# A change to a kernel

A Trainium2 kernel in raw Bass. Each change is traced through the code before it is run; then its result is given, and at the end why.

## The inputs

From the reference program:

~~~python
D_MODEL = 1024
BATCH = 1
SEQ = 2048
DEPTH = 1
CHUNK = 64
Q_BLOCK = 128
MLA_HEADS = 8
MLA_NOPE = 64
MLA_ROPE = 32
MLA_V = 64
MLA_Q_RANK = 256
MLA_KV_RANK = 128
ROPE_THETA = 10000.0
D_MLA = MLA_HEADS * MLA_V
HG_HEADS = 4
HG_DK = 128
HG_DV = 128
D_HG = HG_HEADS * HG_DV
D_MIX = D_MLA + D_HG
IN_SIZES = (MLA_Q_RANK, MLA_KV_RANK, MLA_ROPE, HG_HEADS * HG_DK, HG_HEADS * HG_DV, HG_HEADS * HG_DK, HG_HEADS * HG_DV)
IN_COLS = sum(IN_SIZES)
N_GROUPS = 4
EXPERTS_PER_GROUP = 8
N_EXPERTS = N_GROUPS * EXPERTS_PER_GROUP
TOP_K = 2
D_EXPERT = 512
MOE_BLOCK = 128
RMS_EPS = 1e-6
LN_EPS = 1e-5
ALPHA = (2.0 * DEPTH) ** 0.25
BETA = (8.0 * DEPTH) ** -0.25
kernel_name = "hybrid_mla_hgrn2_hiermoe_deepnorm"
~~~

The reference program's inputs, by name, type and shape:

~~~text
x: float32 [1, 2048, 1024]
positions: int32 [1, 2048]
w_in: float32 [1, 1024, 2464]
q_norm_g: float32 [1, 256]
w_uq: float32 [1, 256, 768]
kv_norm_g: float32 [1, 128]
w_ukv: float32 [1, 128, 1024]
mla_out_g: float32 [1, 512]
hg_lb_logits: float32 [2, 512]
hg_norm_g: float32 [1, 128]
w_out: float32 [1, 1024, 1024]
ln1_g: float32 [1, 1024]
ln1_b: float32 [1, 1024]
w_router_group: float32 [1, 1024, 4]
b_router_group: float32 [1, 4]
w_router_expert: float32 [1, 1024, 32]
b_router_expert: float32 [1, 32]
w1: float32 [1, 32, 1024, 512]
w3: float32 [1, 32, 1024, 512]
w2: float32 [1, 32, 512, 1024]
ln2_g: float32 [1, 1024]
ln2_b: float32 [1, 1024]
~~~

## The kernel

This version passes the check below. Parts that the changes do not touch are left out, as marked.

~~~python
from contextlib import ExitStack
import numpy as np
import concourse.bass as bass
from concourse import mybir
F32 = mybir.dt.float32
I32 = mybir.dt.int32
U32 = mybir.dt.uint32
F32R = mybir.dt.float32r
ALU = mybir.AluOpType
ACT = mybir.ActivationFunctionType
AX = mybir.AxisListType.X
P = 128
SEQ, DM = 2048, 1024
KT = DM // P
Q_RANK, KV_RANK, ROPE = 256, 128, 32
NOPE, VD, HEADS = 64, 64, 8
# ... lines 17 to 21 left out
NT = SEQ // P
# ... lines 23 to 28 left out
NBP = NB + 3
# ... lines 30 to 45 left out
LATE = 4
# ... lines 47 to 54 left out
        self.op, self.cell, self.sem = op, cell, sem
# ... lines 56 to 114 left out
def phase_a(nc, t, d):
    with ExitStack() as ctx:
        sb = lambda name, shape, dt=F32: ctx.enter_context(nc.sbuf_tensor(name, shape, dt))
        sems = []
        def sem(name):
            sems.append(nc.alloc_semaphore(name))
            return sems[-1]
# ... lines 122 to 168 left out
        w_loaded = t["w_in_loaded"]
# ... lines 170 to 181 left out
        with nc.Block() as block:
            @block.sync
            def _(sp):
# ... lines 185 to 216 left out
                sp.dma_start(pos_i, d["positions"].broadcast_to([P, SEQ])).then_inc(pos_loaded, 16)
                sp.wait_ge(xT_stored, 32 * (NS - 1))
                sp.wait_ge(g_done, 2 * NS)
                for j in range(1, NS):
                    if j > 1:
                        sp.wait_ge(c_done, 2 * j - 2)
                    with sp.Fori(0, 2) as half:
                        at = bass.ds(half * (KT // 2), KT // 2)
                        for n, x in enumerate((xh, xl)):
# ... lines 226 to 230 left out
            def _(pe):
# ... lines 232 to 240 left out
                def project(out, w, cols, x, k):
                    pe.matmul(out, wh[w][:, k, cols], xh[x][:, k, :], start=(k == 0), stop=False)
                    pe.matmul(out, wh[w][:, k, cols], xl[x][:, k, :], start=False, stop=False)
                    return pe.matmul(out, wl[w][:, k, cols], xh[x][:, k, :], start=False, stop=(k == KT - 1))
                def project_rows(b, i, w):
                    at = slice(i * P, (i + 1) * P)
# ... lines 247 to 251 left out
                def project_four(pair, starts, x, done, lo, hi):
                    for step in range(lo, hi):
                        h, part = divmod(step, 4)
                        for k in range(part * KT // 4, (part + 1) * KT // 4):
                            ins = project(pair[h // 2][:, h % 2 * SPAN:(h % 2 + 1) * SPAN], "f", slice(starts[h], starts[h] + P), x, k)
# ... lines 257 to 278 left out
                def span(m, last):
# ... lines 280 to 288 left out
                    for h in range(HG):
                        for k in range(KT):
                            ins = project(U[2 + h // 2][:, h % 2 * SPAN:(h % 2 + 1) * SPAN], "q", slice(h * P, (h + 1) * P), 0, k)
# ... lines 292 to 329 left out
                    def update(i):
                        for h in range(HG):
                            for j in range(P // C):
                                rows = slice(j * C, (j + 1) * C)
# ... lines 334 to 363 left out
                def sums(j):
# ... lines 365 to 367 left out
                    for n, (lo, hi) in enumerate(((0, 1), (1, 3))):
# ... lines 369 to 386 left out
            def _(act):
                def x_part(l, x, banks):
                    for n in range(4):
                        act.wait_ge(x_turned, l * 4 + 1 + n)
                        nc.scalar.copy(xh[x][:, 2 * n:2 * n + 2, :], banks[n][:].rearrange("p (k n) -> p k n", k=2)).then_inc(xh_ready, 1)
                def split_half(w, k, n):
                    nc.scalar.copy(wh[w][:, k:k + KT // 2, 0:n], wl[w][:, k:k + KT // 2, 0:n].bitcast(F32)).then_inc(w_hi, 1)
                def split_w(part, w, n):
                    act.wait_ge(w_loaded[part], 32)
# ... lines 396 to 404 left out
                act.wait_ge(w_loaded[0], 32)
                split_half("f", 0, D_HG)
                x_part(0, 0, X)
                act.wait_ge(w_loaded[5], 32)
# ... lines 409 to 411 left out
                for part, w in list(enumerate("fiqg"))[1:]:
# ... lines 413 to 418 left out
                def span(m, last):
# ... lines 420 to 453 left out
                    for i in range(2):
                        act.wait_ge(k_turned, m * 2 + 1 + i)
                        nc.scalar.copy(kt[:, i], heads(U[2 + i])).then_inc(kt_ready, 1)
# ... lines 457 to 465 left out
                def raws(j):
# ... lines 467 to 471 left out
                    for n in range(2):
                        b = first[:, n * SPAN:(n + 1) * SPAN]
                        nc.scalar.copy(raw(j, n), b).then_inc(c_raw, 1)
                        nc.scalar.square(csq[:, j % 2, n, :], b).then_inc(c_sq, 1)
                    act.wait_ge(c_done, 2 * j + 2)
                    nc.scalar.copy(raw(j, 2), second[:, 0:SPAN]).then_inc(c_raw, 1)
                    nc.scalar.square(csq[:, j % 2, 2, :], second[:, 0:SPAN]).then_inc(c_sq, 1)
                    nc.scalar.copy(t["krp"][0:64, j * SPAN:(j + 1) * SPAN], second[0:64, SPAN:2 * SPAN]).then_inc(kr_ready, 1)
                def roots(j):
# ... lines 481 to 483 left out
                    for n, rank in enumerate((KV_RANK, Q_RANK)):
# ... lines 485 to 489 left out
                for j in range(1, NS):
                    if j == NS - 1:
                        act.wait_ge(angles, 10)
                        nc.scalar.activation(t["trig"][:], ang[:], ACT.Sin).then_inc(sines, 1)
# ... lines 494 to 501 left out
            def _(v):
                def x_part(l, x, banks):
                    for n in range(4):
                        v.wait_ge(xh_ready, l * 4 + 1 + n)
                        v.tensor_tensor(xl[x][:, 2 * n:2 * n + 2, :], banks[n][:].rearrange("p (k n) -> p k n", k=2),
                                        xh[x][:, 2 * n:2 * n + 2, :].bitcast(F32), ALU.subtract).then_inc(xl_ready, 1)
                def split_half(part, w, k, n):
                    v.wait_ge(w_hi, part * 2 + 1 + k // (KT // 2))
                    lo = wl[w][:, k:k + KT // 2, 0:n]
                    v.tensor_tensor(lo, lo.bitcast(F32), wh[w][:, k:k + KT // 2, 0:n].bitcast(F32), ALU.subtract).then_inc(w_lo, 1)
# ... lines 512 to 523 left out
                step(v.tensor_tensor(lbl[:, 0, :], lbl[:, 0, :], lbm[:], ALU.subtract))
                step(v.tensor_tensor(lbl[:, 1, :], lbl[:, 1, :], lbm[:], ALU.subtract))
# ... lines 526 to 534 left out
                for part, w in list(enumerate("fiqg"))[1:]:
# ... lines 536 to 538 left out
                def span(m, last):
# ... lines 540 to 568 left out
                    v.tensor_tensor(lmx[:, :, 1:NC + 1], b4[:, :, :, C - 1], b4[:, :, :, C // 2 - 1], ALU.subtract).then_inc(carry, 1)
# ... lines 570 to 577 left out
                    v.tensor_tensor(bc, bc, mid, ALU.subtract).then_inc(centred, 1)
# ... lines 579 to 614 left out
                def normalise(j):
# ... lines 616 to 619 left out
                    at = slice(j * SPAN, (j + 1) * SPAN)
# ... lines 621 to 632 left out
                for j in range(1, NS):
                    if j == 1:
                        angle(2, v.tensor_scalar(ang[:], ang[:], col(C_INVF), None, ALU.mult))
                    elif j == 2:
# ... lines 637 to 639 left out
                    elif j == 3:
                        subtract_turns(6, PI2_A)
                    elif j == 4:
                        subtract_turns(7, PI2_B)
                    elif j == 5:
                        subtract_turns(8, PI2_C)
                    elif j == 6:
# ... lines 647 to 650 left out
                angle(11, v.tensor_scalar(t["trig"][:], t["trig"][:], col(C_SIGN), None, ALU.mult))
                v.wait_ge(kr_ready, NS - 1)
                v.tensor_tensor(t["krp"][0:64, 0:TAIL_AT], t["krp"][0:64, 0:TAIL_AT], t["trig"][0:64, 0:TAIL_AT], ALU.mult).then_inc(angles, 1)
        nc.clear_and_free_semaphores(sems)
        nc.all_engine_barrier()
NQ = NT // 2
HEAD_STEPS = [list(range(NQ)) if h % 2 == 0 else list(range(NQ))[::-1] for h in range(HEADS)]
STEPS_B = [(h, q) for h in range(HEADS) for q in HEAD_STEPS[h]]
NI = len(STEPS_B)
PIECES = [[(2 * q + i) // 4 + 1 for i in range(2)] for _, q in STEPS_B]
EXP_AT = [[sum(map(sum, PIECES[:n])) + i * PIECES[n][0] for i in range(2)] for n in range(NI)]
UNIT_AT = [sum(q + 1 for _, q in STEPS_B[:n]) for n in range(NI + 1)]
UNITS = [(n, g) for n in range(NI) for g in range(STEPS_B[n][1] + 1)]
NU = len(UNITS)
LAG, RING, FOLD_LAG = 4, 6, 1
# ... lines 666 to 687 stand in the diff
    if n > NI:
        return range(NU, SLOTS) if i == 0 else range(0)
    a, b = UNIT_AT[n - 1], UNIT_AT[n]
# ... lines 691 to 697 stand in the diff
    return order
S_ORDER = bank_order()
S_AT = {e: n for n, e in enumerate(S_ORDER)}
NTB = 2
LAST_PREP = max(n for n in range(NI) for i in range(2) if prep_in(n, i))
def phase_b(nc, t, d):
    with ExitStack() as ctx:
        sb = lambda name, shape, dt=F32: ctx.enter_context(nc.sbuf_tensor(name, shape, dt))
        sem = lambda name: ctx.enter_context(nc.semaphore(name))
        psum = lambda name, n=512: ctx.enter_context(nc.psum_tensor(name, [P, n], F32))
# ... lines 708 to 715 stand in the diff
        oT = sb("oT", [P, 2, 2 * P])
        a = sb("a_out", [P, 4, 2, VD])
        mx = sb("mx", [P, 4, 4])
        mxa = sb("mxa", [P, 2 * NI])
        nmx = sb("nmx", [P, 2 * NI])
        rsum = sb("rsum", [P, 2 * NI, 4])
        rin = sb("rin", [P, 2 * NI])
# ... lines 723 to 729 stand in the diff
        o_copied = sem("o_copied"); o_folded = sem("o_folded"); cleared = sem("cleared"); rs_ready = sem("rs_ready"); rin_ready = sem("rin_ready")
        a_ready = sem("out_ready"); a_stored = [sem(f"out_stored{i}") for i in range(4)]
# ... lines 732 to 737 stand in the diff
            return min(512, (2 * STEPS_B[n][1] + i + 1) * P - j * 512)
        def pair_halves(n, g):
            return ((0, 0), (0, 1), (1, 1)) if g == STEPS_B[n][1] else ((0, 0), (0, 1), (1, 0), (1, 1))
        with nc.Block() as block:
            @block.sync
# ... lines 743 to 749 stand in the diff
                    sp.dma_start(wv[:, g % 2], wkv_d[g, 1].rearrange("p x c -> p (x c)")).then_inc(w_loaded[g % 2], 16)
                weights(0)
                weights(1)
                w_out = d["w_out"][0].rearrange("(k p) n -> p k n", p=P)
                for n, (h, q) in enumerate(STEPS_B):
                    if n == LAST_PREP + 1:
# ... lines 756 to 762 stand in the diff
                for i in range(4):
                    sp.wait_ge(a_stored[i], 16 * NI // 4)
            @block.tensor
            def _(pe):
                for c in range(4):
                    if c == 3:
                        pe.wait_ge(late, 1)
                    ins = pe.matmul(S[c][:], t["fold"][0:64, :], t["krp"][0:64, c * 512:(c + 1) * 512], start=True, stop=True)
                    ins.then_inc(folded, 1)
# ... lines 772 to 777 stand in the diff
                        n, i, j = who
                        pe.wait_ge(exp_done, EXP_AT[n][i] + j + 1)
                    elif who[0] == "q":
                        pe.wait_ge(q_copied, Q_AT[PREP_NO[who]] + 1)
# ... lines 782 to 787 stand in the diff
                def project(p):
                    kind, h, c = p
                    x, g = h % 2, h // 2 % 2
                    at = slice(c * 512, (c + 1) * 512)
# ... lines 792 to 798 stand in the diff
                    elif kind == "q":
                        for k in range(2):
                            ins = pe.matmul(b[:], wq[:, g, k, x, :], t["cqn"][:, k, at], start=(k == 0), stop=(k == 1))
                    else:
                        for i in range(4):
                            ins = pe.matmul(b[:, i * P:(i + 1) * P], t["ckvn"][:, (4 * c + i) * P:(4 * c + i + 1) * P],
                                            wv[:, g], start=True, stop=True)
# ... lines 806 to 822 stand in the diff
                    if u >= NTB:
                        pe.wait_ge(t_lo, u - NTB + 1)
                    b = T[u % NTB]
                    for m, (kk, i) in enumerate(pair_halves(n, g)):
# ... lines 827 to 829 left out
                def weigh(u):
                    n, g = UNITS[u]
                    h, q = STEPS_B[n]
# ... lines 833 to 836 left out
                    if g % 2 == 0:
                        at = PREP_NO["v", h - h % 2, g // 2]
# ... lines 839 to 842 left out
                    for m, (kk, w) in enumerate(((0, ph), (1, ph), (1, pl), (0, pl))):
                        narrow = kk == 1 and g == q
                        o = out[:, P:2 * P] if narrow else out
                        at = slice(2 * P, 3 * P) if narrow else slice(kk * 2 * P, (kk + 1) * 2 * P)
                        ins = pe.matmul(o, v[:, 2 * g + kk], w[:, u % RING, at], start=(g == 0 and m == 0), stop=(g == q and m == 3))
                    ins.then_inc(weighed, 1)
                def fold(n):
                    pe.wait_ge(o_copied, n + 1)
                    for i in range(2):
# ... lines 852 to 865 stand in the diff
                            if LAG <= s < NU + LAG:
# ... lines 867 to 895 stand in the diff
                        act.wait_ge(nmx_ready, tile + 1)
                        if n >= 2:
                            act.wait_ge(turned, UNIT_AT[n - 1])
                        if n == 0 and i == 0:
                            act.wait_ge(cleared, 1)
                    nc.scalar.activation(probs(n, i)[:, j * 512:j * 512 + w], S[S_AT["score", (n, i, j)] % 4][:, 0:w], ACT.Exp, scale=SCALE,
                                         bias=nmx[:, tile:tile + 1], accum_out=rsum[:, tile, j:j + 1]).then_inc(exp_done, 1)
                def cast(u):
# ... lines 904 to 907 left out
                    nc.scalar.copy(ph[:, u % RING, 0:w], T[u % NTB][:, 0:w]).then_inc(t_hi, 1)
                def copy_o(n):
                    act.wait_ge(weighed, UNIT_AT[n + 1])
# ... lines 911 to 918 stand in the diff
                        pieces = PIECES[n][i] if n < NI else 0
                        for k in range(max(len(slots), pieces)):
                            if k < len(slots):
                                if slots[k] < NU:
                                    cast(slots[k])
                                if slots[k] in COPY_SLOT:
                                    copy_o(COPY_SLOT[slots[k]])
# ... lines 926 to 944 stand in the diff
                for n in range(2):
                    v.scalar_tensor_tensor(t["cqn"][:, n, at], t["late_raw"][:, 1 + n, :], t["gq"][:, n:n + 1], root[:, 1, :],
                                           ALU.mult, ALU.mult).then_inc(late, 1)
                v.memset(rsum[:], 0.0).then_inc(cleared, 1)
                def rope(p):
                    kind, h, c = p
# ... lines 951 to 957 stand in the diff
                    v.wait_ge(v_hi, V_AT[PREP_NO[p] + 1])
                    for x in range(2):
                        rows = vs[:, (h + x) % 3, 4 * c:4 * c + 4]
                        v.tensor_tensor(rows[:, :, VD:2 * VD], b[:].rearrange("p (i x c) -> p x i c", i=4, x=2)[:, x],
                                        rows[:, :, 0:VD].bitcast(F32), ALU.subtract).then_inc(v_lo, 1)
# ... lines 963 to 969 stand in the diff
                    for j in range(pieces):
                        b, w = S[S_AT["score", (n, i, j)] % 4], width(n, i, j)
                        v.wait_ge(scored, part + j + 1)
                        if j == pieces - 1:
# ... lines 974 to 976 left out
                    v.wait_ge(mx_part, part + pieces)
                    v.tensor_reduce(mxa[:, tile:tile + 1], mx[:, tile % 4, 0:pieces], AX, ALU.max).then_inc(mx_all, 1)
                    v.wait_ge(mx_all, tile + 1)
                    v.tensor_scalar(nmx[:, tile:tile + 1], mxa[:, tile:tile + 1], -SCALE, None, ALU.mult).then_inc(nmx_ready, 1)
                def rest(u):
                    w = len(pair_halves(*UNITS[u])) * P
                    v.wait_ge(t_hi, u + 1)
                    v.tensor_tensor(pl[:, u % RING, 0:w], T[u % NTB][:, 0:w], ph[:, u % RING, 0:w].bitcast(F32),
                                    ALU.subtract).then_inc(t_lo, 1)
                def invert(n):
                    both = slice(2 * n, 2 * n + 2)
# ... lines 988 to 991 left out
                def divide(n):
                    both = slice(2 * n, 2 * n + 2)
                    v.wait_ge(rin_ready, n + 1)
                    v.wait_ge(o_folded, n + 1)
                    if n >= 4:
# ... lines 997 to 1010 stand in the diff
                            if s in COPY_SLOT:
# ... lines 1012 to 1017 stand in the diff
    bc = lambda a, k: a.unsqueeze(2).broadcast_to([P, w, k])
    row = lambda a, k: t["rows"][:, a:a + k].unsqueeze(1).broadcast_to([P, w, k])
    go(v.tensor_reduce(s["gmax"][:], G, AX, ALU.max))
    go(v.tensor_tensor(t["gexp"][:, pair, :], G, bc(s["gmax"][:], NG), ALU.subtract))
# ... lines 1022 to 1027 left out
    for k, (src, m) in enumerate(((s["e1"], s["m1"]), (s["e2"], s["m2"]))):
# ... lines 1029 to 1036 left out
    go(v.tensor_tensor(t["de"][:, pair], s["m2"][:], s["m1"][:], ALU.subtract))
# ... lines 1038 to 1060 left out
        self.eng, self.sem, self.base, self.n = eng, sem, base, 0
# ... lines 1062 to 1065 left out
def phase_c(nc, t, d):
    with ExitStack() as ctx:
        sb = lambda name, shape, dt=F32: ctx.enter_context(nc.sbuf_tensor(name, shape, dt))
        sem = lambda name: ctx.enter_context(nc.semaphore(name))
# ... lines 1070 to 1106 left out
        pair_at = lambda p: slice(2 * p, 2 * p + 2) if isinstance(p, int) else bass.ds(2 * p, 2)
        zd = d["z"][0:SEQ].rearrange("(s i p) n -> s i p n", p=P, i=2)
        W_ORDER = (4, 5, 6, 7, 0, 1, 2, 3)
        w_loaded = t["wo_raw_loaded"] + [sem(f"wo_loaded{i}") for i in range(4)]
# ... lines 1111 to 1121 left out
        with nc.Block() as block:
            @block.sync
            def _(sp):
# ... lines 1125 to 1128 left out
                for n, k in enumerate(W_ORDER[4:]):
                    sp.dma_start(words(4 + n), w[:, k]).then_inc(w_loaded[4 + n], 16)
# ... lines 1131 to 1156 left out
            def _(pe):
                def share(m, i, part):
# ... lines 1159 to 1165 left out
                    for half in range(2):
                        at = slice(half * 512, (half + 1) * 512)
                        for k in range(4):
                            w = wh[:, 4 * part + k, at], wl[:, 4 * part + k, at]
                            for n, (x, y) in enumerate(((hi, w[0]), (lo, w[0]), (hi, w[1]))):
                                ins = pe.matmul(M[2 * i + half][:], x[:, i, k, :], y, start=(part == 1 and k == 0 and n == 0),
# ... lines 1172 to 1174 left out
                def project(m, i):
                    share(m, i, 1)
                    if i == 0:
                        turn_a(m, 1)
                    share(m, i, 0)
# ... lines 1180 to 1187 left out
                def route(n, i):
# ... lines 1189 to 1191 left out
                    for half in range(2):
                        for k in range(4):
                            ins = pe.transpose(H[half][:, k * P:(k + 1) * P], hp[:, i, (4 * half + k) * P:(4 * half + k + 1) * P], t["ident"][:])
# ... lines 1195 to 1215 left out
                def step(m, first):
                    turn_a(m, 0)
                    project(m, 0)
# ... lines 1219 to 1223 left out
                    project(m, 1)
# ... lines 1225 to 1237 left out
            def _(act):
                def split_r(m, i):
# ... lines 1240 to 1242 left out
                    nc.scalar.copy(rh[:, i], rts[:, :, i * P:(i + 1) * P]).then_inc(rh_ready, 1)
                def turned(n, i):
                    act.wait_ge(h_turned, 2 * n + 2)
                    act.wait_ge(l_done, n)
                    nc.scalar.copy(hT[:, i, 4:8, :], H[1][:].rearrange("p (k n) -> p k n", k=4)).then_inc(hT_act, 1)
# ... lines 1248 to 1264 left out
                def step(m, first, last):
                    for i in range(2):
# ... lines 1267 to 1269 left out
                        nc.scalar.copy(ah[:, i], A[0][:].rearrange("p (k n) -> p k n", k=4)).then_inc(ah_ready, 1)
# ... lines 1271 to 1284 left out
                for n, k in enumerate(W_ORDER):
# ... lines 1286 to 1291 left out
                    act.wait_ge(w_loaded[n], 16)
                    if k < 4:
                        nc.scalar.activation(wh[:, k], words(n), ACT.Copy, scale=ga[:, k:k + 1]).then_inc(wh_ready, 1)
                    else:
                        nc.scalar.copy(wh[:, k], words(n)).then_inc(wh_ready, 1)
# ... lines 1297 to 1306 left out
            def _(v):
# ... lines 1308 to 1315 left out
                def split_r(m, i):
                    v.wait_ge(rh_ready, m * 2 + i + 1)
                    v.tensor_tensor(rl[:, i], rts[:, :, i * P:(i + 1) * P], rh[:, i].bitcast(F32), ALU.subtract).then_inc(rl_ready, 1)
                def split_a(m, i):
                    v.wait_ge(ah_ready, m * 2 + i + 1)
                    v.tensor_tensor(al[:, i], A[0][:].rearrange("p (k n) -> p k n", k=4), ah[:, i].bitcast(F32),
                                    ALU.subtract).then_inc(al_ready, 1)
# ... lines 1323 to 1325 left out
                def step(m, first, last):
# ... lines 1327 to 1332 left out
                    for i in range(2):
# ... lines 1334 to 1338 left out
                        for half in range(2):
                            sl = slice(half * 512, (half + 1) * 512)
                            v.scalar_tensor_tensor(hp[:, i, sl], xs[:, i, sl], ALPHA, M[2 * i + half][:], ALU.mult, ALU.add).then_inc(res, 1)
                        for half in range(2):
                            v.wait_ge(res, m * 4 + 2 * i + half + 1)
                            v.bn_stats(st[:, i, half, :], hp[:, i, half * 512:(half + 1) * 512]).then_inc(stats, 1)
# ... lines 1345 to 1352 left out
                        v.tensor_scalar(hp[:, i], hp[:, i], mv[:, i, 0:1], rstd[:, i:i + 1], ALU.subtract, ALU.mult).then_inc(h_steps, 1)
# ... lines 1354 to 1374 left out
                for n, k in enumerate(W_ORDER):
# ... lines 1376 to 1381 left out
                    if k < 4:
                        v.scalar_tensor_tensor(wl[:, k], words(n), ga[:, k:k + 1], wh[:, k].bitcast(F32),
                                               ALU.mult, ALU.subtract).then_inc(wl_ready, 1)
                    else:
                        v.tensor_tensor(wl[:, k], words(n), wh[:, k].bitcast(F32), ALU.subtract).then_inc(wl_ready, 1)
# ... lines 1387 to 1397 left out
def phase_d(nc, t, d):
    with ExitStack() as ctx:
        sb = lambda name, shape, dt=F32: ctx.enter_context(nc.sbuf_tensor(name, shape, dt))
        sem = lambda name: ctx.enter_context(nc.semaphore(name))
# ... lines 1402 to 1410 left out
        order = sb("order", [P, NBP + 2]); packed = sb("packed", [P, NBP - 1])
# ... lines 1412 to 1419 left out
        late = slice(NT - LATE, NT)
        at = {}
        with nc.Block() as block:
            @block.vector
            def _(v):
# ... lines 1425 to 1429 left out
                choose(v, go, t, s, late, LATE)
# ... lines 1431 to 1438 left out
                step(v.tensor_tensor(bbeg[:], bend[:], nblk[:], ALU.subtract))
                spots(v, go, t, s, late, LATE)
# ... lines 1441 to 1457 left out
                step(v.tensor_tensor(scaled_lo[:], scaled[:], scaled_hi[:].bitcast(F32), ALU.subtract))
# ... lines 1459 to 1518 left out
            def _(sp):
# ... lines 1520 to 1523 left out
                sp.dma_start(d["z"][SEQ:SEQ + P], d["h"][0:P]).then_inc(copied, 16)
                sp.wait_ge(copied, 16)
def phase_e(nc, t, d):
    with ExitStack() as ctx:
        sb = lambda name, shape, dt=F32: ctx.enter_context(nc.sbuf_tensor(name, shape, dt))
        sem = lambda name: ctx.enter_context(nc.semaphore(name))
# ... lines 1530 to 1586 left out
        with nc.Block() as block:
            @block.sync
            def _(sp):
# ... lines 1590 to 1599 left out
                def stage(b):
                    if isinstance(b, int) and b == 0:
                        return
                    order = Order(sp, b)
# ... lines 1604 to 1609 left out
                order = Order(sp, last)
# ... lines 1611 to 1648 left out
            def _(pe):
                def turn_x(b):
# ... lines 1651 to 1654 left out
                    def turn(side):
# ... lines 1656 to 1701 left out
                def stage(b):
                    order = Order(pe, b)
# ... lines 1704 to 1711 left out
            def split_hi(act, w, b, o=1, before=0):
                def split(o, before):
# ... lines 1714 to 1716 left out
                    nc.scalar.copy(w.hi[:], w.words(o).bitcast(F32)).then_inc(w.hi_ready, 1)
# ... lines 1718 to 1721 left out
            def split_lo(v, w, b, o=1, before=0):
                def split(o, before):
                    v.wait_ge(w.hi_ready, o)
                    v.tensor_tensor(w.words(o), w.words(o).bitcast(F32), w.hi[:].bitcast(F32), ALU.subtract).then_inc(w.lo_ready, 1)
# ... lines 1726 to 1730 left out
            def _(act):
                def x_part(b):
                    for n in range(2):
# ... lines 1734 to 1736 left out
                        nc.scalar.copy(xh[:, 4 * n:4 * n + 4, :], four(X[n][:])).then_inc(xh_ready, 1)
# ... lines 1738 to 1743 left out
                def stage(b):
                    later = not isinstance(b, int) or b > 0
                    order = Order(act, b)
# ... lines 1747 to 1760 left out
                    nc.scalar.copy(uh, four(U[:])).then_inc(uh_ready, 1)
# ... lines 1762 to 1765 left out
                order = Order(act, last)
# ... lines 1767 to 1769 left out
            def _(v):
# ... lines 1771 to 1774 left out
                def x_part(b):
                    for n in range(2):
                        v.wait_ge(xh_ready, b * 2 + 1 + n)
                        v.tensor_tensor(xl[:, 4 * n:4 * n + 4, :], four(X[n][:]), xh[:, 4 * n:4 * n + 4, :].bitcast(F32),
                                        ALU.subtract).then_inc(xl_ready, 1)
# ... lines 1780 to 1791 left out
                def stage(b):
                    later = not isinstance(b, int) or b > 0
                    order = Order(v, b)
# ... lines 1795 to 1806 left out
                    v.tensor_tensor(ul, four(U[:]), uh.bitcast(F32), ALU.subtract).then_inc(ul_ready, 1)
# ... lines 1808 to 1813 left out
                order = Order(v, last)
# ... lines 1815 to 1817 left out
def phase_f(nc, t, d):
    with ExitStack() as ctx:
        sb = lambda name, shape, dt=F32: ctx.enter_context(nc.sbuf_tensor(name, shape, dt))
        sem = lambda name: ctx.enter_context(nc.semaphore(name))
# ... lines 1822 to 1833 left out
        with nc.Block() as block:
# ... lines 1835 to 1849 left out
            def _(act):
# ... lines 1851 to 1867 left out
                nc.scalar.copy(gp[:], g2[:]).then_inc(gain_ready, 1)
# ... lines 1869 to 1883 left out
            def _(v):
                hold = Hold("memset", t["cell"], held_v)
                def moment(i):
                    mean, less = mv[:, i, 0:1], mv[:, i, 1:2]
                    v.wait_ge(sums, i + 1)
                    v.scalar_tensor_tensor(less, mean, mean, s2[:, i:i + 1], ALU.mult, ALU.subtract).then_inc(spread, 1)
                def measure(i):
                    v.wait_ge(z_loaded[i], 16)
                    for half in range(2):
                        v.bn_stats(st[:, i, half], z[:, i, half * 512:(half + 1) * 512]).then_inc(stats, 1)
# ... lines 1894 to 1924 left out
def build(nc, d):
    with ExitStack() as ctx:
# ... lines 1927 to 1935 left out
        t["w_in_loaded"] = [ctx.enter_context(nc.semaphore(f"w_in_loaded{i}")) for i in range(len(W_PARTS) + 2)]
        t["x_loaded"] = ctx.enter_context(nc.semaphore("x_loaded"))
        t["wo_raw_loaded"] = [ctx.enter_context(nc.semaphore(f"wo_raw_loaded{i}")) for i in range(4)]
# ... lines 1939 to 2017 left out
~~~

## The check

Each version is built for the chip and then run in the instruction-level simulator with its race detector on. The run must end, and the outputs must be finite and agree with the reference within bounds. A version can fail by a data race, a semaphore race, a deadlock, NaN or inf, wrong values, a read of memory that it has not written, or a refusal by the build. The simulator fills memory that was never written with NaN and refuses most reads of bytes that still belong to an earlier tile. The race detector takes semaphore waits and drains, with what follows from them, as order. Queue order serves between TensorE's matmuls and transposes, except in the row-tile case below; on another engine it does not order a compute instruction's write after an earlier compute instruction's read, whatever the distance. It also counts as data races, when nothing orders them, two engines on one PSUM bank and 32-partition quadrant, reads included; two matmuls from different row tiles of one tiling mode into one bank and quadrant; and two Pool instructions in which different Q7 cores both read or both write the same 16 partitions, the cores being counted from each operand's start partition. A wait on an engine's compute instruction covers its earlier compute instructions. Most reads of SBUF or PSUM bytes last written under another tensor's name are refused, padding included.

## Change 1, to the kernel above

~~~diff
--- before.py
+++ after.py
@@ -666,22 +666,31 @@
 FOLD_SLOT = {UNIT_AT[n + 1] - 1 + LAG + FOLD_LAG: n for n in range(NI)}
 COPY_SLOT = {UNIT_AT[n + 1] - 1 + LAG: n for n in range(NI)}
 SLOTS = NU + LAG + FOLD_LAG
-def prep_of(h):
-    return [(kind, h, c) for c in range(4) for kind in (("k", "q", "v") if h % 2 == 0 else ("q",))]
-PREP = [p for h in range(HEADS) for p in prep_of(h)]
+def q_chunk(s):
+    h, c = s // 4, s % 4
+    return ("q", h, c if h % 2 == 0 else 3 - c)
+NQC = 4 * HEADS
+QRING = 4
+PROLOGUE = [("k", 0, 0), ("q", 0, 0), ("v", 0, 0), ("q", 0, 1)]
+FIRST_STEPS = {(0, 0): [("k", 0, 1)], (0, 1): [("v", 0, 1), ("q", 0, 2)], (1, 0): [("k", 0, 2)], (1, 1): [("v", 0, 2)],
+               (2, 0): [("k", 0, 3)], (2, 1): [("v", 0, 3)]}
+V_STEPS = {(3, 0): 0, (4, 1): 1, (6, 1): 2, (7, 0): 3}
+def prep_in(n, i):
+    h, turn = STEPS_B[n][0], n % NQ
+    out = list(FIRST_STEPS.get((n, i), []))
+    if h % 2 == 1 and h + 1 < HEADS:
+        if i == 0 and turn % 2 == 0:
+            out.append(("k", h + 1, turn // 2))
+        if (turn, i) in V_STEPS:
+            out.append(("v", h + 1, V_STEPS[turn, i]))
+    if i == 1 and n % 2 == 1 and n // 2 + 3 < NQC:
+        out.append(q_chunk(n // 2 + 3))
+    return out
+PREP = PROLOGUE + [p for n in range(NI) for i in range(2) for p in prep_in(n, i)]
 PREP_NO = {p: n for n, p in enumerate(PREP)}
 V_AT = [sum(2 * (p[0] == "v") for p in PREP[:n]) for n in range(len(PREP) + 1)]
 K_AT = [sum(2 * (p[0] == "k") for p in PREP[:n]) for n in range(len(PREP) + 1)]
 Q_AT = [sum(p[0] == "q" for p in PREP[:n]) for n in range(len(PREP) + 1)]
-def prep_in(n, i):
-    h, q = STEPS_B[n]
-    if q > 3 or h + 1 == HEADS:
-        return []
-    pieces = prep_of(h + 1)
-    per = len(pieces) // 4
-    turn = q if h % 2 == 0 else 3 - q
-    mine = pieces[turn * per:(turn + 1) * per]
-    return mine[:per // 2] if i == 0 else mine[per // 2:]
 def slots_in(n, i):
     if n == 0:
         return range(0)
@@ -691,7 +700,7 @@
     mid = a + (b - a + 1) // 2
     return range(a, mid) if i == 0 else range(mid, b)
 def bank_order():
-    order = [("prep", p) for p in prep_of(0)]
+    order = [("prep", p) for p in PROLOGUE]
     for n in range(NI):
         for i in range(2):
             order += [("score", (n, i, j)) for j in range(PIECES[n][i])] + [("prep", p) for p in prep_in(n, i)]
@@ -708,8 +717,9 @@
         wq = sb("wq", [P, 2, 2, 2, P])
         wk = sb("wk", [P, 2, 2 * NOPE])
         wv = sb("wv", [P, 2, 2 * VD])
-        qT = sb("qT", [P, 2, SEQ])
-        kT = sb("kT", [P, 4, SEQ])
+        qst = sb("q_raw", [P, 2, 512])
+        qh = sb("qT_hi", [P, QRING, 512], F32R); ql = sb("qT_lo", [P, QRING, 512], F32R)
+        kh = sb("kT_hi", [P, 3, SEQ], F32R); kl = sb("kT_lo", [P, 3, SEQ], F32R)
         vs = sb("v_split", [P, 3, NT, 2 * VD], F32R)
         pr = [t["krp"]] + [sb(f"pr{i}", [P, SEQ]) for i in range(3)]
         ph = sb("prT_hi", [P, RING, 512], F32R); pl = sb("prT_lo", [P, RING, 512], F32R)
@@ -723,7 +733,8 @@
         S = [psum(f"pS{i}") for i in range(4)]
         T = [psum(f"pT{i}") for i in range(NTB)]
         O = [psum(f"pO{i}") for i in range(2)]
-        w_loaded = [sem("w_loaded0"), sem("w_loaded1")]; folded = sem("folded"); late = sem("late_span"); rope_copied = sem("rope_copied"); rope_again = sem("rope_again")
+        w_loaded = [sem("w_loaded0"), sem("w_loaded1")]; folded = sem("folded"); late = sem("late_span"); rope_copied = sem("rope_copied"); rope_again = sem("rope_again"); rope_lo = sem("rope_lo")
+        k_lo = sem("k_lo"); q_hi = sem("q_hi"); q_lo = sem("q_lo")
         prep = sem("prep"); q_copied = sem("q_copied"); q_roped = sem("q_roped"); k_copied = sem("k_copied"); v_hi = sem("v_hi"); v_lo = sem("v_lo")
         scored = sem("s_scored"); masked = sem("masked"); mx_part = sem("mx_part"); mx_all = sem("mx_all"); nmx_ready = sem("nmx_ready")
         exp_done = sem("exp_done"); turned = sem("turned"); t_hi = sem("t_hi"); t_lo = sem("t_lo"); weighed = sem("weighed")
@@ -732,6 +743,10 @@
         wq_d = d["w_uq"].rearrange("g (k p) x c -> g p k x c", p=P)
         wkv_d = d["w_ukv"]
         ad = d["a"].rearrange("(q i p) c -> q p i c", i=2, p=P)
+        def key_slot(h):
+            return 0 if h % 2 == 0 else 1 + h // 2 % 2
+        def chunk_no(p):
+            return 4 * p[1] + (p[2] if p[1] % 2 == 0 else 3 - p[2])
         def probs(n, i):
             return pr[n % 2 * 2 + i]
         def width(n, i, j):
@@ -743,7 +758,7 @@
             def _(sp):
                 def weights(g):
                     if g > 1:
-                        sp.wait_ge(prep, PREP_NO["q", 2 * g - 3, 3] + 1)
+                        sp.wait_ge(prep, PREP_NO["q", 2 * g - 3, 0] + 1)
                         sp.wait_ge(prep, PREP_NO["v", 2 * g - 4, 3] + 1)
                     sp.dma_start(wq[:, g % 2], wq_d[g]).then_inc(w_loaded[g % 2], 16)
                     sp.dma_start(wk[:, g % 2], wkv_d[g, 0].rearrange("p x c -> p (x c)")).then_inc(w_loaded[g % 2], 16)
@@ -756,7 +771,7 @@
                         sp.wait_ge(prep, len(PREP_NO))
                         for k in range(4):
                             sp.dma_start(t["wo_raw"][:, k], w_out[:, 4 + k]).then_inc(t["wo_raw_loaded"][k], 16)
-                    if n % (2 * NQ) == NQ - 1 and 1 < h // 2 + 1 < HEADS // 2:
+                    if n % (2 * NQ) == 1 and 1 < h // 2 + 1 < HEADS // 2:
                         weights(h // 2 + 1)
                     sp.wait_ge(a_ready, n + 1)
                     sp.dma_start(ad[q, :, :, h * VD:(h + 1) * VD], a[:, n % 4]).then_inc(a_stored[n % 4], 16)
@@ -772,6 +787,7 @@
                 def free_bank(e):
                     if e < 4:
                         pe.wait_ge(rope_copied, 2 * e + 2)
+                        pe.wait_ge(rope_lo, 2 * e + 2)
                         return S[e]
                     kind, who = S_ORDER[e - 4]
                     if kind == "score":
@@ -782,6 +798,7 @@
                         pe.wait_ge(q_roped, Q_AT[PREP_NO[who]] + 1)
                     elif who[0] == "k":
                         pe.wait_ge(k_copied, K_AT[PREP_NO[who] + 1])
+                        pe.wait_ge(k_lo, K_AT[PREP_NO[who] + 1])
                     else:
                         pe.wait_ge(v_lo, V_AT[PREP_NO[who] + 1])
                     return S[e % 4]
@@ -792,7 +809,7 @@
                     if c == 0 and x == 0 and kind == "k":
                         pe.wait_ge(w_loaded[g], h // 4 * 48 + 48)
                     b = free_bank(S_AT["prep", p])
-                    if h < 2 and c == 3:
+                    if c == 3 and h < 2:
                         pe.wait_ge(late, 5)
                     if kind == "k":
                         ins = pe.matmul(b[:], wk[:, g], t["ckvn"][:, at], start=True, stop=True)
@@ -806,17 +823,20 @@
                     ins.then_inc(prep, 1)
                 def score(n, i):
                     h, q = STEPS_B[n]
-                    x, at = h % 2, slice((2 * q + i) * P, (2 * q + i + 1) * P)
+                    x, slot, at = h % 2, n // 2 % QRING, slice((2 * q + i) % 4 * P, ((2 * q + i) % 4 + 1) * P)
                     if i == 0:
-                        if h == 2:
+                        if h == 3:
                             pe.wait_ge(rope_again, 2)
                         pe.wait_ge(k_copied, K_AT[PREP_NO["k", h - x, q // 2] + 1])
-                        pe.wait_ge(q_copied, 4 * h + q // 2 + 1)
-                        pe.wait_ge(q_roped, 4 * h + q // 2 + 1)
+                        pe.wait_ge(k_lo, K_AT[PREP_NO["k", h - x, q // 2] + 1])
+                        pe.wait_ge(q_hi, n // 2 + 1)
+                        pe.wait_ge(q_lo, n // 2 + 1)
                     for j in range(PIECES[n][i]):
                         b, w = free_bank(S_AT["score", (n, i, j)]), width(n, i, j)
                         keys = slice(j * 512, j * 512 + w)
-                        pe.matmul(b[:, 0:w], qT[:, x, at], kT[:, h % 4, keys], start=True, stop=True).then_inc(scored, 1)
+                        pe.matmul(b[:, 0:w], qh[:, slot, at], kh[:, key_slot(h), keys], start=True, stop=False)
+                        pe.matmul(b[:, 0:w], qh[:, slot, at], kl[:, key_slot(h), keys], start=False, stop=False)
+                        pe.matmul(b[:, 0:w], ql[:, slot, at], kh[:, key_slot(h), keys], start=False, stop=True).then_inc(scored, 1)
                 def turn(u):
                     n, g = UNITS[u]
                     pe.wait_ge(exp_done, EXP_AT[n][1] + g // 2 + 1)
@@ -852,14 +872,12 @@
                         ins = pe.matmul(O[n % 2][:, 2 * P + i * VD:2 * P + (i + 1) * VD], oT[:, n % 2, i * P:(i + 1) * P], t["stack"][:],
                                         start=True, stop=True)
                     ins.then_inc(o_folded, 1)
-                for p in prep_of(0):
+                for p in PROLOGUE:
                     project(p)
                 for n in range(NI + 2):
                     for i in range(2):
                         if n < NI:
                             score(n, i)
-                            for p in prep_in(n, i):
-                                project(p)
                         for s in slots_in(n, i):
                             if s < NU:
                                 turn(s)
@@ -867,29 +885,39 @@
                                 weigh(s - LAG)
                             if s in FOLD_SLOT:
                                 fold(FOLD_SLOT[s])
+                        if n < NI:
+                            for p in prep_in(n, i):
+                                project(p)
             @block.scalar
             def _(act):
                 for c in range(4):
                     act.wait_ge(folded, c + 1)
                     for x in range(2):
                         half = slice(64 - 64 * x, 128 - 64 * x)
-                        nc.scalar.copy(kT[half, x, c * 512:(c + 1) * 512], S[c][half, :]).then_inc(rope_copied, 1)
+                        nc.scalar.copy(kh[half, x, c * 512:(c + 1) * 512], S[c][half, :]).then_inc(rope_copied, 1)
                 def copy(p):
                     kind, h, c = p
                     m, at = PREP_NO[p], slice(c * 512, (c + 1) * 512)
                     b = S[S_AT["prep", p] % 4]
                     act.wait_ge(prep, m + 1)
                     if kind == "q":
-                        half = slice(h % 2 * 64, h % 2 * 64 + 64)
-                        nc.scalar.copy(qT[half, h % 2, at], b[half, :]).then_inc(q_copied, 1)
+                        half, no = slice(h % 2 * 64, h % 2 * 64 + 64), chunk_no(p)
+                        if no >= 2:
+                            act.wait_ge(q_lo, no - 1)
+                        nc.scalar.copy(qst[half, no % 2], b[half, :]).then_inc(q_copied, 1)
                     elif kind == "k":
                         for x in range(2):
                             half = slice(x * 64, x * 64 + 64)
-                            nc.scalar.copy(kT[half, (h + x) % 4, at], b[half, :]).then_inc(k_copied, 1)
+                            nc.scalar.copy(kh[half, key_slot(h + x), at], b[half, :]).then_inc(k_copied, 1)
                     else:
                         for x in range(2):
                             nc.scalar.copy(vs[:, (h + x) % 3, 4 * c:4 * c + 4, 0:VD],
                                            b[:].rearrange("p (i x c) -> p x i c", i=4, x=2)[:, x]).then_inc(v_hi, 1)
+                def round_q(p):
+                    no = chunk_no(p)
+                    act.wait_ge(q_copied, no + 1)
+                    act.wait_ge(q_roped, no + 1)
+                    nc.scalar.copy(qh[:, no % QRING], qst[:, no % 2]).then_inc(q_hi, 1)
                 def exp(n, i, j):
                     w, tile = width(n, i, j), 2 * n + i
                     if j == 0:
@@ -911,8 +939,11 @@
                     if n >= 2:
                         act.wait_ge(o_folded, n - 1)
                     nc.scalar.copy(oT[:, n % 2], O[n % 2][:, 0:2 * P]).then_inc(o_copied, 1)
-                for p in prep_of(0):
+                for m, p in enumerate(PROLOGUE):
                     copy(p)
+                    if p[0] == "q":
+                        round_q(p)
+                rounding = []
                 for n in range(NI + 2):
                     for i in range(2):
                         slots = slots_in(n, i)
@@ -926,19 +957,34 @@
                             if k < pieces:
                                 exp(n, i, k)
                             if k == 0 and n < NI:
-                                for p in prep_in(n, i):
-                                    copy(p)
+                                for p in rounding:
+                                    round_q(p)
+                        if n < NI:
+                            for p in prep_in(n, i):
+                                copy(p)
+                            rounding = [p for p in prep_in(n, i) if p[0] == "q"]
             @block.gpsimd
             def _(pool):
-                pool.wait_ge(rope_copied, 8)
-                for x in range(2):
-                    half = slice(64 - 64 * x, 128 - 64 * x)
-                    nc.gpsimd.tensor_copy(kT[half, 2 + x], kT[half, x]).then_inc(rope_again, 1)
+                for no in range(NQC):
+                    pool.wait_ge(q_hi, no + 1)
+                    nc.gpsimd.tensor_tensor(ql[:, no % QRING], qst[:, no % 2], qh[:, no % QRING].bitcast(F32), ALU.subtract).then_inc(q_lo, 1)
+                    if no == 3:
+                        pool.wait_ge(rope_copied, 8)
+                        pool.wait_ge(rope_lo, 8)
+                        nc.gpsimd.tensor_copy(kh[0:64, 2], kh[0:64, 1]).then_inc(rope_again, 1)
+                        nc.gpsimd.tensor_copy(kl[0:64, 2], kl[0:64, 1]).then_inc(rope_again, 1)
             @block.vector
             def _(v):
                 at = slice(TAIL_AT, SEQ)
                 v.tensor_tensor(t["krp"][0:64, at], t["krp"][0:64, at], t["trig"][0:64, at], ALU.mult).then_inc(late, 1)
                 root = t["late_root"]
+                def rope_rest(c):
+                    for x in range(2):
+                        half, at = slice(64 - 64 * x, 128 - 64 * x), slice(c * 512, (c + 1) * 512)
+                        v.wait_ge(rope_copied, 2 * c + 1 + x)
+                        v.tensor_tensor(kl[half, x, at], S[c][half, :], kh[half, x, at].bitcast(F32), ALU.subtract).then_inc(rope_lo, 1)
+                for c in range(4):
+                    rope_rest(c)
                 v.reciprocal(root, root).then_inc(late, 1)
                 v.wait_ge(late, 2)
                 v.scalar_tensor_tensor(t["ckvn"][:, at], t["late_raw"][:, 0, :], t["gkv"][:, 0:1], root[:, 0, :], ALU.mult, ALU.mult).then_inc(late, 1)
@@ -951,7 +997,18 @@
                     m, at = PREP_NO[p], slice(c * 512, (c + 1) * 512)
                     v.wait_ge(prep, m + 1)
                     half = slice(64 - h % 2 * 64, 128 - h % 2 * 64)
-                    v.tensor_tensor(qT[half, h % 2, at], S[S_AT["prep", p] % 4][half, :], t["trig"][half, at], ALU.mult).then_inc(q_roped, 1)
+                    no = chunk_no(p)
+                    if no >= 2:
+                        v.wait_ge(q_lo, no - 1)
+                    v.tensor_tensor(qst[half, no % 2], S[S_AT["prep", p] % 4][half, :], t["trig"][half, at], ALU.mult).then_inc(q_roped, 1)
+                def split_k(p):
+                    kind, h, c = p
+                    at, b = slice(c * 512, (c + 1) * 512), S[S_AT["prep", p] % 4]
+                    for x in range(2):
+                        half = slice(x * 64, x * 64 + 64)
+                        v.wait_ge(k_copied, K_AT[PREP_NO[p]] + 1 + x)
+                        v.tensor_tensor(kl[half, key_slot(h + x), at], b[half, :], kh[half, key_slot(h + x), at].bitcast(F32),
+                                        ALU.subtract).then_inc(k_lo, 1)
                 def split_v(p):
                     kind, h, c = p
                     b = S[S_AT["prep", p] % 4]
@@ -963,7 +1020,9 @@
                 def ready(p):
                     if p[0] == "q":
                         rope(p)
-                    elif p[0] == "v":
+                    elif p[0] == "k":
+                        split_k(p)
+                    else:
                         split_v(p)
                 def peak(n, i):
                     tile, pieces, part = 2 * n + i, PIECES[n][i], EXP_AT[n][i]
@@ -997,14 +1056,12 @@
                         v.wait_ge(a_stored[n % 4], 16 * (n // 4))
                     v.tensor_tensor(a[:, n % 4], O[n % 2][:, 2 * P:2 * P + 2 * VD].rearrange("p (i c) -> p i c", i=2),
                                     rin[:, both].unsqueeze(2).broadcast_to([P, 2, VD]), ALU.mult).then_inc(a_ready, 1)
-                for p in prep_of(0):
+                for p in PROLOGUE:
                     ready(p)
                 for n in range(NI + 2):
                     for i in range(2):
                         if n < NI:
                             peak(n, i)
-                            for p in prep_in(n, i):
-                                ready(p)
                         for s in slots_in(n, i):
                             if s < NU:
                                 rest(s)
@@ -1012,6 +1069,9 @@
                                 invert(COPY_SLOT[s])
                             if s in FOLD_SLOT:
                                 divide(FOLD_SLOT[s])
+                        if n < NI:
+                            for p in prep_in(n, i):
+                                ready(p)
 def choose(v, go, t, s, pair, w):
     logits = t["lg"][:, pair, :]
     G, E = logits[:, :, 0:NG], logits[:, :, NG:NG + NE]
~~~

### Trace

1. Hunks in order.
 - Prep scheduling becomes `PROLOGUE`, `FIRST_STEPS`, `V_STEPS`, `q_chunk`, and a new `prep_in`. `bank_order` starts from `PROLOGUE`.
 - `qT`/`kT` become `qst` [2,512], `qh`/`ql` [4,512], `kh`/`kl` [3,2048].
 - New semaphores are `rope_lo`, `k_lo`, `q_hi`, `q_lo`. New helpers are `key_slot` and `chunk_no`.
 - SP weight reload waits on `("q", 2g-3, 0)` and is issued at `n % 16 == 1`.
 - PE gets new bank waits, three matmuls per score piece, and projects after the slots.
 - ACT copies q to `qst` and adds `round_q`. Pool computes `ql` and copies the rope rows.
 - DVE adds `rope_rest` and `split_k`, and `ready` moves after the slots.

2. Does every piece appear once, in chunk order? The prologue gives q chunks 0 and 1, and (0,1) gives chunk 2. Odd n at i=1 gives n//2+3: n=1 gives 3, n=9 gives 7, n=57 gives 31, n=59 gives 32, which is excluded. That is 32 chunks, ascending. For odd heads `q_chunk` returns c = 3 - s%4 and `chunk_no` inverts it: q(1,0) is 7. `Q_AT` therefore equals the chunk number. k(0,1..3) come at n=0,1,2. Later k pieces come at turns 0,2,4,6 and v pieces at turns 3,4,6,7 of each odd head below 7.

3. Are keys ready in time? `K_AT[PREP_NO["k", h - x, q // 2] + 1]`: n=2 needs chunk 1 (made at n=0), n=4 chunk 2 (n=1), n=6 chunk 3 (n=2). Head 2 begins at n=16 with all of k(2,·) issued by n=14. At odd heads the first wait is for chunk 3, already met.

4. Key slots: even heads use 0, heads 1 and 5 use 1, heads 3 and 7 use 2. During head 1, k(2,c) writes `kh[0:64, 0]` and `kh[64:128, 2]`. Head 0 read slot 0 last. ACT waits `prep`, a PE increment issued after head 0's scores, and a wait covers earlier PE work. DVE's `kl` write follows `k_copied`, so it inherits that. Head 5 prepares slots 0 and 2, last read by heads 4 and 3. No reader is overtaken.

5. Rope rows. `rope_copied` reaches 2c+1 after S[c][64:128] is copied. DVE then reads those partitions while ACT may read S[c][0:64]: same bank, different quadrants, which the Trainium skill's PSUM page allows. Projects into S[e] wait for both counts at 2e+2. Pool copies slot 1 rows 0:64 into slot 2 after both counts reach 8. No one rewrites `kh[0:64, 1]`, and ACT's later write to slot 2 touches 64:128. The reader is head 3 (n=24), which waits `rope_again` 2. Head 2 uses slot 0, so moving the wait from h==2 to h==3 loses nothing. Fold 3 needs `late` 1, which DVE raises before `rope_rest`, and `late` 2..5 follow with the same counts. The inner `at` is local to the function.

6. `qst` has two slots. Chunk 2 lands in slot 0: ACT and DVE both wait `q_lo` ≥ 1, raised when Pool has finished chunk 0, and Pool had waited `q_hi` 1, so ACT's rounding read is also done. Chunk 31 waits 30, meaning chunk 29 is complete. Head 0 fills 0:64 from ACT and 64:128 from DVE; odd heads swap. `round_q` waits both counts at no+1, so no unwritten half is read.

7. `qh` ring: is chunk 4 written over chunk 0 while it is read? Chunk 4 is projected at (3,1), and chunk 0 was scored at n=0,1. ACT's `prep` wait in `copy` precedes the rounding at (4,0), and Pool follows `q_hi`. PE reads chunk s at n=2s after waiting `q_hi` and `q_lo` ≥ s+1. Chunk 31 is made at n=57, rounded at (58,0), read at n=62. The `k == 0` branch always runs for n < NI, since pieces ≥ 1.

8. S banks: entries 0..3 are k, q, v, q, matching e<4. The first score is e=4 and waits `k_copied` and `k_lo` at 2. PE, ACT, DVE emit score, slots, then projects; `bank_order` lists scores before preps, the same relative S order. `split_k` waits `K_AT + 1 + x`, so ACT and DVE again sit in different quadrants of one bank. Q copy and rope use opposite halves.

9. Can a cycle form? At (n,i) PE scores; DVE peaks; ACT interleaves casts and exps; PE turns need `t_lo` from `rest`, which needs the casts. Then PE's project may wait for exp(n,i,j), which ACT issues before its copies. ACT's copy of chunk no waits `q_lo` no-1, whose rounding came at least one step earlier (chunk 2: prologue; chunk 4: chunk 2 rounded at (1,0)). `round_q` needs `q_roped` from DVE's `ready` of the preceding step. Pool's extra waits after no=3 are rope counts met early. Every edge points backwards in the common order.

10. v slots: head 1's v(2,0) at n=11 writes slots 2 and 0. Head 0's last weigh is at slot UNIT_AT[8]+3, within step 9, before that project on PE. Head 3 writes slots 1 and 2, last read by heads 1 and 2. v(0,1) at (0,1) precedes g=2, first needed by step 2's units. Closed by the `prep` wait in ACT's copy.

11. Weights: weights(2) is issued at n=17 after q(1,0) (chunk 7, n=9) and v(0,3). It is needed by k(4,0) at n=24, waiting 96. weights(3) at n=33 serves k(6,0) at n=40, after q(3,0). q of an even head comes later than its k(·,0): n=11 against n=8, n=27 against n=24. `LAST_PREP` becomes 57, and the loads at n=58 wait for all preps.

12. Operand rules: `qh`, `ql`, `kh`, `kl` are all F32R written as F32R. Pool touches SBUF only. All its operands start at partition 0, so each core keeps its own partitions. DVE subtracts take one PSUM input. Score groups run start, middle, stop in one bank with `scored` on the last. The fp32 product becomes hi·hi + hi·lo + lo·hi; the lost lo·lo term is small.

13. Space: q and k grow from 16+32=48 KiB to 4+16+48=68 KiB. Phase b then sums to: weights 6, q/k 68, `vs` 24, `pr` 24, `ph`/`pl` 24, `oT` and `a` 4, small ones about 4, so about 154 KiB. Persistent `krp`, `cqn`, `ckvn`, `trig` add roughly 40 by use, if they stand alone, about 194 of roughly 208. The allocations in `build` and whether `wo_raw` shares bytes are left out, so the total cannot be formed. The wait on all preps before `wo_raw` fits sharing, but does not prove it.

14. Weighing: no printed line yields a race, cycle or unwritten read. The riskiest new access is `round_q` and Pool rewriting ring slot no%4, closed by ACT's `act.wait_ge(prep, m + 1)` after the old chunk's scores, then `q_hi`. The residual risk is a space refusal from unseen allocations. The forecast is a pass.

Verdict before the run: it passes the check (chance of passing: 83 in 100).

### Result

The version passed the check. It also gave the right result on a Trainium2 chip.

## Why change 1 passed

A near version deadlocked:

~~~text
DeadlockException: Deadlock detected!
simulate(): machine quiescent with 25 timeline(s) still parked — deadlock:
  core 0 I-11439: parked on SemWait { wait: SyncWait { sync_type: semaphore, id: 119, ant_name: Some("q_hi"), wait_mode: sem_ge_imm, wait_value: Some(7), wait_reg: None }, receive_overhead_ns: 35 }
  core 0 I-11826: parked on SemWait { wait: SyncWait { sync_type: semaphore, id: 121, ant_name: Some("prep"), wait_mode: sem_ge_imm, wait_value: Some(15), wait_reg: None }, receive_overhead_ns: 11 }
[cut]
~~~

From that version to this one:

~~~diff
--- before.py
+++ after.py
@@ -879,6 +879,4 @@
                         if n < NI:
                             score(n, i)
-                            for p in prep_in(n, i):
-                                project(p)
                         for s in slots_in(n, i):
                             if s < NU:
@@ -888,4 +886,7 @@
                             if s in FOLD_SLOT:
                                 fold(FOLD_SLOT[s])
+                        if n < NI:
+                            for p in prep_in(n, i):
+                                project(p)
             @block.scalar
             def _(act):
@@ -959,7 +960,8 @@
                                 for p in rounding:
                                     round_q(p)
-                                for p in prep_in(n, i):
-                                    copy(p)
-                                rounding = [p for p in prep_in(n, i) if p[0] == "q"]
+                        if n < NI:
+                            for p in prep_in(n, i):
+                                copy(p)
+                            rounding = [p for p in prep_in(n, i) if p[0] == "q"]
             @block.gpsimd
             def _(pool):
@@ -1061,6 +1063,4 @@
                         if n < NI:
                             peak(n, i)
-                            for p in prep_in(n, i):
-                                ready(p)
                         for s in slots_in(n, i):
                             if s < NU:
@@ -1070,4 +1070,7 @@
                             if s in FOLD_SLOT:
                                 divide(FOLD_SLOT[s])
+                        if n < NI:
+                            for p in prep_in(n, i):
+                                ready(p)
 def choose(v, go, t, s, pair, w):
     logits = t["lg"][:, pair, :]
~~~

The easiest place to break was the bank ring at (7, 1), the first step with a prep piece after four score pieces (`15 // 4 + 1 = 4`). The project there takes the bank of `("score", (7, 1, 0))`, so `free_bank` waits for `pe.wait_ge(exp_done, EXP_AT[n][i] + j + 1)`. ACT runs `cast(slots[k])` ahead of `exp(n, i, k)`. That cast copies from `T[u % NTB]`, which only this half-step's `turn(s)` fills; the cast's own wait line is left out.

In the near version PE projected before those turns. PE waited for the exp, ACT's cast for a turn behind the project: a cycle. The message fits. Chunk 6 has `PREP_NO` 14, so `prep` 15 is its copy or rope, likely DVE's `ready`. `q_hi` 7 is likely Pool at `no` = 6. PE's and ACT's waits are cut.

Here PE runs `turn`, `weigh` and `fold`, then `project(p)`. ACT's copies follow all exps and DVE's `ready` follows `rest`, so neither waits for `prep` before feeding those turns. The code's queue orders decide this. The kernel before the change was protected by `if q > 3`: at most two score pieces per half-step there, so no project reused a bank of the current half-step.

The trace in hindsight. The forecast was right. Step 9 decided it, with step 8's orders: "PE's project may wait for exp(n,i,j), which ACT issues before its copies" is the real edge. It never reached the count at (7, 1), nor said that the cast standing before the exp needs PE's turns ahead of the project, so "Every edge points backwards" was asserted more than traced. It also rested on the cast's wait, whose lines are left out. Step 14 ranked the ring rewrite as riskiest instead. Step 13 could not form the space total; the build and the run settle that doubt.

To carry over. When work that takes banks from a shared ring moves to steps with more pieces, count back by the ring size to the previous holder, and check that whatever the releasing engine runs before that release needs nothing queued behind the waiting instruction.
